# A change to a kernel

A Trainium2 kernel in Tile for eight cores. Each change is traced through the code before it is run; then its result is given, and at the end why.

## The inputs

From the reference program:

~~~python
D_MODEL = 1024
BATCH = 1
SEQ = 256
DEPTH = 2
EPS = 1e-6
HEAD_DIM = 64
ATT_HEADS = 4
ATT_WIDTH = ATT_HEADS * HEAD_DIM
DILATED_PATTERNS = ((128, 1), (512, 4), (2048, 16))
ATT_BLOCK = 128
REL_BUCKETS = 32
REL_MAX_DISTANCE = 2048
GLA_HEADS = 4
GLA_DK = 64
GLA_DV = 128
GLA_RANK = 16
GLA_TAU = 16.0
GLA_CHUNK = 64
CONV_CH = 256
CONV_WIDTH = 3
MIX_WIDTH = ATT_WIDTH + GLA_HEADS * GLA_DV + CONV_CH
SPLIT_SIZES = (ATT_WIDTH, ATT_WIDTH, ATT_WIDTH,
               GLA_HEADS * GLA_DK, GLA_HEADS * GLA_DK,
               GLA_HEADS * GLA_DV, GLA_HEADS * GLA_DV,
               GLA_RANK,
               CONV_CH, CONV_CH, CONV_CH)
IN_COLS = 3 * ATT_WIDTH + 2 * GLA_HEADS * GLA_DK + 2 * GLA_HEADS * GLA_DV + GLA_RANK + 3 * CONV_CH
FFN_DENSE = 2816
N_EXPERTS = 8
TOP_K = 2
FFN_EXPERT = 3584
N_DENSE = (DEPTH + 1) // 2
N_MOE = DEPTH // 2
kernel_name = "hybrid_dilated_gla_shortconv_moe"
_drawn_inputs = setup_float32
def setup_float32(seed: int = 0) -> dict:
    key = jax.random.key(0)
    ks = jax.random.split(key, 20)
    f32 = jnp.float32
    def nrm(k, shape, fan_in):
        return jax.random.normal(k, shape, f32) * fan_in ** -0.5
    def gain(k, shape):
        return 1.0 + 0.02 * jax.random.normal(k, shape, f32)
    return {
        "x": jax.random.normal(ks[0], (BATCH, SEQ, D_MODEL), f32),
        "w_mix_in": nrm(ks[1], (DEPTH, D_MODEL, IN_COLS), D_MODEL),
        "w_mix_out": nrm(ks[2], (DEPTH, MIX_WIDTH, D_MODEL), MIX_WIDTH),
        "g_mix": gain(ks[3], (DEPTH, D_MODEL)),
        "rel_bias": 0.2 * jax.random.normal(ks[4], (REL_BUCKETS, ATT_HEADS), f32),
        "gla_w_gate": nrm(ks[5], (DEPTH, GLA_RANK, GLA_HEADS * GLA_DK), GLA_RANK),
        "gla_b_gate": 0.1 * jax.random.normal(ks[6], (DEPTH, GLA_HEADS * GLA_DK), f32),
        "gla_g_norm": gain(ks[7], (DEPTH, GLA_DV)),
        "conv_w": nrm(ks[8], (DEPTH, CONV_WIDTH, CONV_CH), CONV_WIDTH),
        "g_ffn": gain(ks[9], (DEPTH, D_MODEL)),
        "ffn_w1": nrm(ks[10], (N_DENSE, D_MODEL, FFN_DENSE), D_MODEL),
        "ffn_w3": nrm(ks[11], (N_DENSE, D_MODEL, FFN_DENSE), D_MODEL),
        "ffn_w2": nrm(ks[12], (N_DENSE, FFN_DENSE, D_MODEL), FFN_DENSE),
        "moe_router": nrm(ks[13], (N_MOE, D_MODEL, N_EXPERTS), D_MODEL),
        "moe_w1": nrm(ks[14], (N_MOE, N_EXPERTS, D_MODEL, FFN_EXPERT), D_MODEL),
        "moe_w3": nrm(ks[15], (N_MOE, N_EXPERTS, D_MODEL, FFN_EXPERT), D_MODEL),
        "moe_w2": nrm(ks[16], (N_MOE, N_EXPERTS, FFN_EXPERT, D_MODEL), FFN_EXPERT),
        "g_final": gain(ks[17], (D_MODEL,)),
    }
def setup_float32(seed=0):
    import zlib
    import numpy as np
    out = dict(_drawn_inputs(seed))
    spreads = {}
    factors = {}
    for name, (base, spread) in spreads.items():
        noise = np.random.default_rng([zlib.crc32(name.encode()), seed]).standard_normal(out[name].shape)
        drawn = base * np.exp(spread * noise) if base else spread * noise
        out[name] = __import__('jax').numpy.asarray(drawn.astype(out[name].dtype))
    for name, factor in factors.items():
        out[name] = (out[name] * factor).astype(out[name].dtype)
    return out
def setup_inputs():
    return {k: jnp.asarray(v).astype(jnp.bfloat16) for k, v in setup_float32(0).items()}
~~~

## The kernel

This version passes the check below.

~~~python
import contextlib
import math
import numpy as np
import concourse.bass as bass
from concourse import mybir
F32 = mybir.dt.float32
F16 = mybir.dt.float16
BF = mybir.dt.bfloat16
ACT = mybir.ActivationFunctionType
ALU = mybir.AluOpType
AX = mybir.AxisListType
ENG = mybir.EngineType
GROUP = [list(range(8))]
EPS = 1e-6
CAP = 96
REST = 160
RING = 28
WARM = 6
N_START = 3
N_FFN = 6
N_MIX = 15
MESH = ("core_a", "core_b", "hbm")
PAIR = ("core_a", "core_b")
def input_shard_spec():
    return {
        "w_mix_out": (None, None, MESH),
        "rel_bias": (None, PAIR),
        "gla_w_gate": (None, None, PAIR),
        "gla_b_gate": (None, PAIR),
        "conv_w": (None, None, PAIR),
        "g_ffn": (None, MESH),
        "g_final": (MESH,),
        "ffn_w1": (None, None, MESH),
        "ffn_w3": (None, None, MESH),
        "ffn_w2": (None, MESH, None),
        "moe_router": (None, MESH, None),
        "moe_w1": (None, MESH, None, None),
        "moe_w3": (None, MESH, None, None),
        "moe_w2": (None, MESH, None, None),
    }
def _bucket(d):
    max_exact = 16
    if d < max_exact:
        return d
    r = np.float32(np.log(np.float32(d) / np.float32(max_exact))) / np.float32(math.log(2048 / max_exact))
    return min(max_exact + int(np.float32(r) * np.float32(16)), 31)
def _tables():
    onehot = np.zeros((32, 384), np.float16)
    lnm = np.full((1, 384), -1e30, np.float32)
    for u in range(384):
        d = 255 - u
        if d < 0:
            continue
        m = (1 if d <= 128 else 0) + (1 if d % 4 == 0 else 0) + (1 if d % 16 == 0 else 0)
        if m:
            onehot[_bucket(d), u] = 1
            lnm[0, u] = math.log(m)
    s, t = np.arange(128)[:, None], np.arange(256)[None, :]
    half = np.concatenate([np.eye(128), s < t[:, :128], s <= t % 128], axis=1).astype(np.float16)
    flip = np.eye(128, dtype=np.float32)[::-1].copy()
    return onehot, lnm, half, flip
def kernel(tc, ins, outs):
    nc = tc.nc
    V, A, P, T, S = nc.vector, nc.scalar, nc.gpsimd, nc.tensor, nc.sync
    onehot_np, lnm_np, half_np, flip_np = _tables()
    with contextlib.ExitStack() as st:
        sb = st.enter_context(tc.sbuf_pool(name="sb", bufs=1))
        mw = st.enter_context(tc.sbuf_pool(name="mw", bufs=RING))
        ps = st.enter_context(tc.psum_pool(name="ps", bufs=8))
        st.enter_context(tc.manual_schedule(engines={ENG.PE, ENG.SP, ENG.Activation, ENG.DVE}))
        def tile(name, shape, dt=F32, bufs=1):
            return sb.tile(shape, dt, name=name, tag=name, bufs=bufs)
        def big(dt=F16):
            return sb.tile([128, 2048], dt, name="big", tag="big", bufs=4)
        def big8():
            return big().rearrange("p (r t) -> p r t", r=8)
        def tmp(n=256, p=128):
            return sb.tile([128, 258], F32, name="tmp", tag="tmp", bufs=12)[0:p, 0:n]
        def ring(k):
            return mw.tile([128, 2048], BF, name="w", tag="w").rearrange("p (k f) -> p k f", k=k)
        def spare():
            return mw.tile([128, 2048], F16, name="w16", tag="w")
        def bank(dt=F32):
            return ps.tile([128, 512 if dt == F32 else 1024], dt, name="bank", tag="bank", bufs=8)
        def act(out, in_, func, bias=0.0, scale=1.0):
            return A.activation(out=out, in_=in_, func=func, bias=bias, scale=scale)
        def ts(out, in0, s1, op0, s2=None, op1=None, eng=V):
            if op1 is None:
                return eng.tensor_scalar(out=out, in0=in0, scalar1=s1, scalar2=None, op0=op0)
            return eng.tensor_scalar(out=out, in0=in0, scalar1=s1, scalar2=s2, op0=op0, op1=op1)
        def tt(out, in0, in1, op, eng=V):
            return eng.tensor_tensor(out=out, in0=in0, in1=in1, op=op)
        def stt(out, in0, scalar, in1, op0, op1, eng=V):
            return eng.scalar_tensor_tensor(out=out, in0=in0, scalar=scalar, in1=in1, op0=op0, op1=op1)
        def const(name, arr, dt, q=A):
            t = tile(name, list(arr.shape), dt)
            q.dma_start(out=t[:], in_=nc.inline_tensor(arr, name="tab_" + name)[:, :])
            return t
        def xbuf(name, shape, dt=F16):
            t = tile(name, shape, dt)
            shared.append(t[:])
            return t[:]
        shared = []
        mg = xbuf("xa", [128, 8, 256])
        hTb = hr = xbuf("xb", [128, 8, 256])
        recv = xbuf("xc", [128, 8, 256])
        yr2 = recv[0:80]
        sall = xbuf("sall", [8, 256], BF)
        la = xbuf("la", [128, 8, 18], F32)
        yr = xbuf("yr", [CAP, 8, 128])
        sa = xbuf("sa", [128, 8, 2], F32)
        cc = st.enter_context(tc.collective(replica_groups=GROUP, shared_outs=shared, sems=14))
        sems = list(cc.sems)
        A.preload_act_table_set("natural_log_exp_and_others")
        x_rows = big(BF).rearrange("p (t d) -> p t d", t=2)
        xin = ins["x"][0].rearrange("(t p) d -> p t d", p=128)
        for t in range(2):
            S.dma_start(out=x_rows[:, t, :], in_=xin[:, t, :])
        gm_b = tile("gm_b", [128, 8], BF)
        rb_b = tile("rb_b", [32, 1], BF)
        vec_b = tile("vec_b", [128, 40], BF)
        vec = tile("vec", [128, 40], F32)
        wg = tile("wg", [128, 2, 64], BF)
        bg_b = tile("bg_b", [128, 2], BF)
        with nc.allow_non_contiguous_dma(reason="small vectors"):
            A.dma_start(out=gm_b[:], in_=ins["g_mix"][0].rearrange("(k p) -> p k", p=128))
            half = const("half", half_np, F16)
            P.dma_start(out=wg[64:80], in_=ins["gla_w_gate"].rearrange("l r c -> r l c"))
            for p0 in (0, 64):
                P.dma_start(out=bg_b[p0 : p0 + 64, :], in_=ins["gla_b_gate"].rearrange("l p -> p l"))
            onehot = const("onehot", onehot_np, F16, P)
            P.dma_start(out=rb_b[:], in_=ins["rel_bias"][:, :])
            lnm = const("lnm", lnm_np, F32, P)
        vec2_b = tile("vec2_b", [128, 40], BF)
        vec2 = tile("vec2", [128, 40], F32)
        def small(col, n, src, p0=0, p1=128):
            vec_b_ = vec_b if 10 <= col < 20 else vec2_b
            with nc.allow_non_contiguous_dma(reason="small vectors"):
                S.dma_start(out=vec_b_[p0:p1, col : col + n], in_=src)
        ident, strict, causal = half[:, 0:128], half[:, 128:256], half[:, 256:512]
        pid = S.partition_id()
        j = S.snap(pid // 2)
        par = S.snap(pid % 2)
        offs = {}
        vpid = V.partition_id()
        vpar = V.snap(vpid % 2, min_val=0, max_val=1)
        def load_mix_in(l, gate=None):
            w = tile("wmix", [128, 8, 400], BF)
            wi = ins["w_mix_in"][l].rearrange("(k p) f -> p k f", p=128)
            for dst, even, odd, n in (
                (320, 1344 + 128 * j, 2576 + 64 * j, 64),
                (384, 2304, 2304, 16),
                (0, 768 + 64 * j, 64 * j, 64),
                (64, 1024 + 64 * j, 256 + 64 * j, 64),
                (128, 1792 + 128 * j, 2320 + 64 * j, 64),
                (192, 1856 + 128 * j, 2832 + 64 * j, 64),
                (256, 1280 + 128 * j, 512 + 64 * j, 64),
            ):
                if n == 16:
                    col = even
                else:
                    if dst not in offs:
                        offs[dst] = nc.s_assert_within(S.snap(even * (1 - par) + odd * par), 0, 3024, skip_runtime_bounds_check_because="a column offset of w_mix_in for some core")
                    col = offs[dst]
                load(w[:, :, dst : dst + n], wi[:, :, bass.ds(col, n)], gate)
            return w
        def load_mix_out(l, gate=None):
            w = tile("wout", [128, 8, 128], BF)
            src = ins["w_mix_out"][l]
            load(w[:, 0:8:2], src[256:768, :].rearrange("(r p) d -> p r d", p=128), gate)
            load(w[64:128, 1:8:2], src[0:256, :].rearrange("(r p) d -> p r d", p=64), gate)
            load(w[0:64, 1:8:2], src[768:1024, :].rearrange("(r p) d -> p r d", p=64), gate)
            return w
        def load(dst, src, gate=None):
            d = S.dma_start(out=dst, in_=src)
            if gate is not None:
                tc.add_manual_dep(
                    d.ins, gate.ins.name,
                    mybir.DependencyInfo(mybir.DependencyClass.Sync, mybir.DependencyReason.DATA),
                    reason="paced load",
                )
        def moe_loads():
            while True:
                for g in range(-1, 15):
                    for m, u in ((1, g + 1), (3, g), (2, g - 1)):
                        if 0 <= u < 14:
                            f = slice(256 * u, 256 * u + 256)
                            if m == 2:
                                t = ring(2)
                                yield (m, u), t, ins["moe_w2"][0, 0][f, :].rearrange("(k p) f -> p k f", p=128)
                            else:
                                t = ring(8)
                                src = ins["moe_w1" if m == 1 else "moe_w3"][0, 0][:, f]
                                yield (m, u), t, src.rearrange("(k p) f -> p k f", p=128)
        moe_iter = moe_loads()
        units = {}
        halves = []
        def prefetch(n, gate=None):
            for _ in range(n):
                if not halves:
                    if len(units) == 42:
                        return
                    key, t, src = next(moe_iter)
                    units[key] = t
                    h = t.shape[1] // 2
                    halves.extend([(t[:, 0:h], src[:, 0:h]), (t[:, h:], src[:, h:])])
                load(*halves.pop(0), gate)
        V.memset(vec_b[:], 0.0)
        V.memset(vec2_b[:], 0.0)
        ones16 = tile("ones16", [128, 512], F16)
        V.memset(ones16[:], 1.0)
        eps = tile("eps", [128, 1])
        V.memset(eps[:], EPS)
        onesb = tile("onesb", [128, 128], BF)
        V.memset(onesb[:], 1.0)
        onesf = tile("onesf", [128, 128], F32)
        V.memset(onesf[:], 1.0)
        def warm(n):
            b = bank()
            for _ in range(n):
                T.matmul(b[:], lhsT=ones16[:, 0:128], rhs=ones16[:], start=True, stop=True)
        warm(5)
        identb = tile("identb", [128, 128], BF)
        V.tensor_copy(identb[:], ident)
        gm = tile("gm", [128, 8])
        V.tensor_copy(gm[:], gm_b[:])
        bgf = tile("bgf", [128, 2])
        hn = tile("hn", [128, 2])
        halfneg = tile("halfneg", [128, 1])
        bscr = nc.dram_tensor("bias_rows", [1, 384], F32)
        bh = tmp()
        rb16 = tile("rb16", [32, 1], F16)
        brow_s = tile("brow_s", [1, 384])
        flip = tile("flip", [128, 128])
        def bias_row():
            V.tensor_copy(rb16[:], rb_b[:])
            brow = bank()
            T.matmul(brow[0:1, 0:384], lhsT=rb16[:], rhs=onehot[:], start=True, stop=True)
            tt(brow_s[:], brow[0:1, 0:384], lnm[:], ALU.add)
        wm = [load_mix_in(0), None]
        G, C = slice(0, 64), slice(64, 128)
        cg = tile("cg", [128, 256], F16)
        junk = tile("junk", [128, 1024], BF)
        ssx = tile("ssx", [128, 2])
        A.activation(out=junk[:], in_=x_rows[:, 0, :], func=ACT.Square, accum_out=ssx[:, 0:1])
        A.activation(out=junk[:], in_=x_rows[:, 1, :], func=ACT.Square, accum_out=ssx[:, 1:2])
        hT0 = big8()
        for k in range(8):
            tp = bank(BF)
            for t in range(2):
                T.transpose(tp[:, 128 * t : 128 * t + 128], x_rows[:, t, 128 * k : 128 * k + 128], identb[:])
            if k in (0, 1, 3, 5, 7):
                ts(hT0[:, k, :], tp[:, 0:256], gm[:, k : k + 1], ALU.mult)
            else:
                act(hT0[:, k, :], tp[:, 0:256], ACT.Copy, scale=gm[:, k : k + 1])
        rx = tile("rx", [128, 2])
        act(rx[:], ssx[:], ACT.Ln, bias=eps[:], scale=1.0 / 1024)
        act(rx[:], rx[:], ACT.Exp, scale=-0.5)
        V.tensor_copy(bgf[:], bg_b[:])
        V.memset(hn[:, 0:1], -0.5)
        V.memset(hn[:, 1:2], 0.0)
        V.tensor_copy(halfneg[:], hn[:, bass.ds(vpar, 1)])
        V.memset(cg[C], 1.0)
        dgs = [tmp(128), tmp(128)]
        for t in range(2):
            ts(dgs[t], ident, rx[:, t : t + 1], ALU.mult)
        bias_row()
        xT = tile("xT", [128, 256])
        rbc0 = tmp()
        wdiag = tile("wdiag", [64, 2, 3, 64], F16)
        bias = tile("bias", [128, 256])
        identf = tile("identf", [128, 128])
        def rstd0():
            rb = bank()
            for t in range(2):
                T.matmul(rb[:, 128 * t : 128 * t + 128], lhsT=onesf[:], rhs=dgs[t], start=True, stop=True)
            V.tensor_copy(rbc0, rb[:, 0:256])
            return rbc0
        def extra0():
            V.tensor_copy(vec[:], vec_b[:])
            for l in range(2):
                for i in range(3):
                    c = 14 + 3 * l + i
                    ts(wdiag[:, l, i, :], half[0:64, 0:64], vec[0:64, c : c + 1], ALU.mult, eng=P)
            bflip = bank()
            T.matmul(bflip[:, 0:256], lhsT=flip[:], rhs=bh, start=True, stop=True)
            act(bias[:], bflip[:, 0:256], ACT.Copy)
        def residual0():
            xob = tile("xob", [128, 2, 128], BF)
            V.tensor_copy(xob[:], x_rows[:, :, bass.ds(128 * vpid, 128)])
            tpx = bank(BF)
            for t in range(2):
                T.transpose(tpx[:, 128 * t : 128 * t + 128], xob[:, t, :], identb[:])
            V.tensor_copy(xT[:], tpx[:, 0:256])
            V.tensor_copy(identf[:], ident)
        small(12, 2, ins["gla_g_norm"].rearrange("l p -> p l"))
        small(14, 6, ins["conv_w"].rearrange("l w p -> p (l w)"), 0, 64)
        S.dma_start(out=flip[:], in_=nc.inline_tensor(flip_np, name="tab_flip")[:, :])
        S.dma_start(out=bscr[:, :], in_=brow_s[:])
        wo = [load_mix_out(0), None]
        small(8, 2, ins["g_ffn"].rearrange("l p -> p l"))
        small(20, 1, ins["g_mix"][1, bass.ds(128 * pid, 128)].rearrange("(p o) -> p o", o=1))
        small(21, 1, ins["g_final"].rearrange("(p o) -> p o", o=1))
        small(24, 8, ins["moe_router"][0])
        S.dma_start(out=bh, in_=bass.AP(bscr, 0, [[1, 128], [1, 256]]))
        fw = {}
        for name in ("ffn_w1", "ffn_w3"):
            for h in range(2):
                t = mw.tile([128, 2048], BF, name="w", tag="w")[:, 0:1408].rearrange("p (k f) -> p k f", k=4)
                load(t, ins[name][0, 512 * h : 512 * h + 512, :].rearrange("(k p) f -> p k f", p=128))
                fw[name, h] = t
        fw2 = [ring(2), ring(2)]
        load(fw2[0], ins["ffn_w2"][0, 0:256, :].rearrange("(k p) f -> p k f", p=128))
        load(fw2[1][0:96, 0, :], ins["ffn_w2"][0, 256:352, :])
        prefetch(N_START)
        def gather(pairs):
            got = []
            for d, src_, pat in pairs:
                sem = sems.pop(0)
                got.append((sem, cc.remote_dma_broadcast_einops(d, src_, remote_sem=sem, repeat=pat), d))
            for sem, inc, d in got:
                cc.wait_inc(sem, inc, acquire=[d])
        def alltoall(dst, src_):
            sem = sems.pop(0)
            inc = cc.remote_dma_broadcast_einops(dst, src_, remote_sem=sem, rearrange="R p S f -> S p R f")
            cc.wait_inc(sem, inc, acquire=[dst])
        E36 = math.exp(36.0)
        def mix(l, hT, rstd, rcol, extra=None):
            w = wm[l]
            def proj(c0, m):
                b = bank()
                for k in range(8):
                    T.matmul(b[0:m, 0:256], lhsT=w[:, k, c0 : c0 + m], rhs=hT[:, k, :], start=(k == 0), stop=(k == 7))
                return b
            def blocks(c0):
                b = bank()
                for t in range(2):
                    for k in range(8):
                        T.matmul(
                            b[64 * t : 64 * t + 64, 0:128],
                            lhsT=w[:, k, c0 : c0 + 64],
                            rhs=hT[:, k, 128 * t : 128 * t + 128],
                            start=(k == 0),
                            stop=(k == 7),
                        )
                return b
            up = tile("up", [64, 258], F16)
            P.memset(up[:, 0:2], 0.0)
            pv = bank()
            for k in range(8):
                T.matmul(pv[0:80, 0:256], lhsT=w[:, k, 320:400], rhs=hT[:, k, :], start=(k == 0), stop=(k == 7))
                if k == 5:
                    rbc = rstd()
            pvs = tile("pvs", [80, 256], F16)
            stt(pvs[:], pv[0:80, 0:256], 1.0, rbc[0:80], ALU.mult, ALU.mult)
            rb2 = tmp(128)
            V.tensor_copy(rb2[G], rbc[G, 0:128])
            V.tensor_copy(rb2[C], rbc[C, 128:256])
            pq = blocks(0)
            qa = tile("qa", [128, 128], F16)
            stt(qa[:], pq[:, 0:128], 0.125, rb2, ALU.mult, ALU.mult)
            zb = bank()
            for t, p in ((0, G), (1, C)):
                T.matmul(zb[p, 0:128], lhsT=wg[64:80, l, :], rhs=pvs[64:80, 128 * t : 128 * t + 128], start=True, stop=True)
            az, mz, cum, dd = (tmp(128) for _ in range(4))
            bg = bgf[:, l : l + 1]
            act(az, zb[:, 0:128], ACT.Abs, bias=bg)
            act(az, az, ACT.Exp, scale=-1.0)
            act(az, az, ACT.Ln, bias=1.0)
            pk = blocks(64)
            ts(mz, zb[:, 0:128], bg, ALU.add, 0.0, ALU.min)
            ka = tile("ka", [128, 128], F16)
            stt(ka[:], pk[:, 0:128], 1.0, rb2, ALU.mult, ALU.mult)
            kd = tile("kd", [128, 128], F16)
            V.tensor_copy(kd[C], ka[G])
            pc = proj(128, 128)
            sb_ = bank()
            T.matmul(sb_[:, 0:128], lhsT=qa[C], rhs=kd[C], start=True, stop=True)
            T.matmul(sb_[:, 128:256], lhsT=qa[C], rhs=ka[C], start=True, stop=True)
            sb0 = bank()
            T.matmul(sb0[:, 0:128], lhsT=qa[G], rhs=ka[G], start=True, stop=True)
            vb = [bank(), bank()]
            def values(t):
                for k in range(8):
                    T.matmul(
                        vb[t][:, 0:128],
                        lhsT=hT[:, k, 128 * t : 128 * t + 128],
                        rhs=w[:, k, 256:384],
                        start=(k == 0),
                        stop=(k == 7),
                    )
            values(0)
            V.tensor_tensor_scan(out=cum, data0=mz, data1=az, initial=0.0, op0=ALU.add, op1=ALU.subtract)
            ts(dd, cum, cum[:, 63:64], ALU.subtract, -576.0, ALU.max)
            rd = tile("rd", [128, 1])
            ts(rd[G], cum[G, 127:128], 1.0 / 16, ALU.mult)
            c_sb = tile("c_sb", [128, 256], F32)
            stt(c_sb[:], pc[:, 0:256], 1.0, rbc, ALU.mult, ALU.mult)
            ek, eq, ex, kt, qt = (tmp(128) for _ in range(5))
            act(ek, dd, ACT.Exp, scale=-1.0 / 16)
            act(eq, dd, ACT.Exp, scale=1.0 / 16)
            act(ex[G], cum[G], ACT.Exp, scale=-1.0 / 16, bias=rd[G])
            act(ex[C], cum[C], ACT.Exp, scale=1.0 / 16)
            stt(kt, ek, 1.0 / E36, ka[:], ALU.max, ALU.mult)
            stt(qt, eq, E36, qa[:], ALU.min, ALU.mult)
            kl = tile("kl", [128, 128], F16)
            ql = tile("ql", [128, 128], F16)
            tt(kl[C], ka[G], ex[G], ALU.mult, eng=P)
            tt(ql[C], qa[C], ex[C], ALU.mult, eng=P)
            ab, ab0 = bank(), bank()
            T.matmul(ab0[:, 0:128], lhsT=kt[G], rhs=qt[G], start=True, stop=True)
            T.matmul(ab[:, 0:128], lhsT=kt[C], rhs=qt[C], start=True, stop=True)
            values(1)
            abx = bank()
            T.matmul(abx[:, 0:128], lhsT=kl[C], rhs=ql[C], start=True, stop=True)
            e2 = tmp()
            act(e2, c_sb[:], ACT.Exp, scale=-1.0)
            v_sb = tile("v_sb", [128, 2, 128], F16)
            act(v_sb[:, 0, :], vb[0][:, 0:128], ACT.Copy, scale=rcol()[:, 0:1])
            lg = tile("lg", [128, 384])
            mx = tile("mx", [128, 2])
            sm = tile("sm", [128, 2])
            pr = tile("pr", [128, 384], F16)
            at = tile("at", [128, 384], F16)
            parts = ((0, 0, 256, sb_), (1, 256, 128, sb0))
            def logits():
                for t, c, n, src in parts:
                    V.tensor_tensor_reduce(
                        out=lg[:, c : c + n], in0=src[:, 0:n], in1=bias[:, 256 - n : 256], scale=1.0, scalar=-3e38,
                        op0=ALU.add, op1=ALU.max, accum_out=mx[:, t : t + 1],
                    )
                ts(mx[:], mx[:], -1.0, ALU.mult)
            def probs(i):
                for t, c, n, _ in parts[i : i + 1]:
                    A.activation(
                        out=pr[:, c : c + n], in_=lg[:, c : c + n], func=ACT.Exp, bias=mx[:, t : t + 1], accum_out=sm[:, t : t + 1]
                    )
            if l:
                logits()
            tt(at[:, 0:128], ab0[:, 0:128], causal[:, 0:128], ALU.mult)
            tt(at[:, 128:256], ab[:, 0:128], causal[:, 0:128], ALU.mult)
            V.tensor_copy(at[:, 256:384], abx[:, 0:128])
            tt(up[:, 2:258], c_sb[G], c_sb[C], ALU.mult)
            act(e2, e2, ACT.Ln, bias=1.0)
            if l:
                probs(0)
            act(v_sb[:, 1, :], vb[1][:, 0:128], ACT.Copy, scale=rcol()[:, 1:2])
            if l:
                probs(1)
            act(e2, e2, ACT.Exp, scale=-1.0)
            ob = bank()
            T.matmul(ob[:, 0:128], lhsT=v_sb[:, 0, 0:128], rhs=at[:, 0:128], start=True, stop=True)
            T.matmul(ob[:, 128:256], lhsT=v_sb[:, 1, 0:128], rhs=at[:, 128:256], start=True, stop=False)
            T.matmul(ob[:, 128:256], lhsT=v_sb[:, 0, 0:128], rhs=at[:, 256:384], start=False, stop=True)
            if extra is not None:
                extra()
                logits()
                probs(0)
                probs(1)
            V.reciprocal(out=sm[:], in_=sm[:])
            for t, c, n, _ in parts:
                ts(pr[:, c : c + n], pr[:, c : c + n], sm[:, t : t + 1], ALU.mult)
            osq = tile("osq", [128, 256], BF)
            act(osq[:], ob[:, 0:256], ACT.Square)
            yb = bank()
            for i in range(3):
                T.matmul(yb[G, 0:256], lhsT=wdiag[:, l, i, :], rhs=up[:, i : i + 256], start=(i == 0), stop=(i == 2))
            sqb = bank()
            T.matmul(sqb[:, 0:256], lhsT=onesb[:], rhs=osq[:], start=True, stop=True)
            ptb = bank(F16)
            for i in range(3):
                T.transpose(ptb[:, 128 * i : 128 * i + 128], pr[:, 128 * i : 128 * i + 128], ident)
            pt = tile("pt", [128, 384], F16)
            V.tensor_copy(pt[:], ptb[:, 0:384])
            oa = yb
            T.matmul(oa[C, 0:128], lhsT=v_sb[:, 0, 0:64], rhs=pt[:, 256:384], start=True, stop=True)
            T.matmul(oa[C, 128:256], lhsT=v_sb[:, 0, 0:64], rhs=pt[:, 0:128], start=True, stop=False)
            T.matmul(oa[C, 128:256], lhsT=v_sb[:, 1, 0:64], rhs=pt[:, 128:256], start=False, stop=True)
            sg, rg = tmp(), tmp()
            both = tile("both", [128, 2, 256])
            P.tensor_copy(cg[G], pvs[G, :])
            tt(sg, c_sb[:], e2, ALU.mult, eng=P)
            stt(both[:, 0], ob[:, 0:256], vec[:, 12 + l : 13 + l], sg, ALU.mult, ALU.mult)
            act(rg, sqb[:, 0:256], ACT.Ln, bias=eps[:], scale=1.0 / 128)
            act(rg, rg, ACT.Exp, scale=halfneg[:])
            tt(both[:, 1], yb[:, 0:256], cg[:], ALU.mult)
            mixed = tile("mixed", [128, 256], F16)
            ready = tt(mixed[:], both[:, bass.ds(vpar, 1), :].rearrange("p a t -> p (a t)"), rg, ALU.mult)
            if not l:
                V.tensor_copy(vec2[:], vec2_b[:])
                residual0()
            warm(9 if l else 3)
            return mixed, ready
        def residual(b, t=slice(0, 256)):
            T.matmul(b, lhsT=identf[:], rhs=xT[:, t], start=True, stop=False)
        def outproj(l, mixed, ready, n):
            b = bank()
            residual(b[:, 0:256])
            gather([(mg, mixed[:], "R p f -> S p R f")])
            prefetch(n, ready)
            for k in range(8):
                T.matmul(b[:, 0:256], lhsT=wo[l][:, k, :], rhs=mg[:, k, :], start=False, stop=(k == 7))
            return b
        def share_h(b, gcol, after):
            xg = tile("xg", [128, 256], F16)
            warm(3)
            ts(xg[:], b[:, 0:256], vec2[:, gcol : gcol + 1], ALU.mult)
            sq = tile("sq", [128, 256], BF)
            act(sq[:], b[:, 0:256], ACT.Square)
            sb1 = bank()
            T.matmul(sb1[0:1, 0:256], lhsT=onesb[:, 0:1], rhs=sq[:], start=True, stop=True)
            srow = tile("srow", [1, 256], BF)
            ready = V.tensor_copy(srow[:], sb1[0:1, 0:256])
            V.tensor_copy(xT[:], b[:, 0:256])
            warm(5)
            hT = hTb
            gather([(hT, xg[:], "R p f -> S p R f"), (sall, srow[:], "R p f -> S (R p) f")])
            after(ready)
            rr = tile("rr", [128, 258])
            def rstd(cols=True):
                rb = bank()
                T.matmul(rb[:, 0:256], lhsT=onesb[0:8, :], rhs=sall, start=True, stop=True)
                for t in range(2 if cols else 0):
                    T.matmul(
                        rb[:, 256 + t : 257 + t], lhsT=sall[:, 128 * t : 128 * t + 128], rhs=onesb[0:8, 0:1], start=True, stop=True
                    )
                n = 258 if cols else 256
                act(rr[:, 0:n], rb[:, 0:n], ACT.Ln, bias=eps[:], scale=1.0 / 1024)
                act(rr[:, 0:n], rr[:, 0:n], ACT.Exp, scale=-0.5)
                return rr[:, 0:256]
            return hT, rstd, (lambda: rr[:, 256:258])
        def combine(part, n, ready):
            warm(10)
            alltoall(recv, part)
            prefetch(n, ready)
            b = bank()
            residual(b[:, 0:256])
            for k in range(8):
                T.matmul(b[:, 0:256], lhsT=ident, rhs=recv[:, k, :], start=False, stop=(k == 7))
            return b
        def after_mix0(ready):
            wm[1] = load_mix_in(1, ready)
            wo[1] = load_mix_out(1, ready)
            prefetch(N_FFN, ready)
        mixed, ready = mix(0, hT0, rstd0, lambda: rx, extra=extra0)
        hT, rstd, rcol = share_h(outproj(0, mixed, ready, 3), 8, after_mix0)
        gT = tile("gT", [128, 3, 256], F16)
        rbc = rstd(False)
        fts = ((0, 128), (128, 128), (256, 96))
        pend = None
        for f, (f0, m) in enumerate(fts):
            b1, b3 = bank(), bank()
            for b, w in ((b1, "ffn_w1"), (b3, "ffn_w3")):
                for k in range(8):
                    T.matmul(
                        b[0:m, 0:256], lhsT=fw[w, k // 4][:, k % 4, f0 : f0 + m], rhs=hT[:, k, :], start=(k == 0), stop=(k == 7)
                    )
            a1, a3, s1 = tmp(), tmp(), tmp()
            tt(a1[0:m], b1[0:m, 0:256], rbc[0:m], ALU.mult)
            act(s1[0:m], a1[0:m], ACT.Exp, scale=-1.0)
            act(s1[0:m], s1[0:m], ACT.Ln, bias=1.0)
            act(s1[0:m], s1[0:m], ACT.Exp, scale=-1.0)
            if pend is not None:
                pend()
            tt(a3[0:m], b3[0:m, 0:256], rbc[0:m], ALU.mult)
            tt(a3[0:m], a3[0:m], a1[0:m], ALU.mult)
            def pend(m=m, f=f, s1=s1, a3=a3):
                tt(gT[0:m, f, :], s1[0:m], a3[0:m], ALU.mult)
        pend()
        part = big8()
        pbs = [bank() for _ in range(4)]
        for f0, f1 in ((0, 1), (1, 2), (2, 3)):
            for r in range(8):
                for f in range(f0, f1):
                    m = fts[f][1]
                    T.matmul(
                        pbs[r // 2][:, 256 * (r % 2) : 256 * (r % 2) + 256],
                        lhsT=fw2[f // 2][0:m, f % 2, 128 * r : 128 * r + 128],
                        rhs=gT[0:m, f, :],
                        start=(f == 0 and r % 2 == 0),
                        stop=(f == 2 and r % 2 == 1),
                    )
        for r in range(0, 8, 2):
            dst = part[:, r : r + 2, :].rearrange("p a b -> p (a b)")
            if r % 4 == 0:
                ready = V.tensor_copy(dst, pbs[r // 2][:])
            else:
                act(dst, pbs[r // 2][:], ACT.Copy)
        hT, rstd, rcol = share_h(combine(part, 3, ready), 20, lambda ready: prefetch(N_MIX, ready))
        mixed, ready = mix(1, hT, rstd, rcol)
        wrg = tile("wrg", [128, 8])
        ts(wrg[:], vec2[:, 24:32], vec2[:, 9:10], ALU.mult)
        iota = tile("iota", [128, 256])
        P.iota(iota[:], pattern=[[1, 256]], base=1, channel_multiplier=0, allow_small_or_imprecise_dtypes=True)
        b = outproj(1, mixed, ready, 3)
        xg = tile("xg", [128, 256], F16)
        V.tensor_copy(xT[:], b[:, 0:256])
        act(xg[:], b[:, 0:256], ACT.Copy, scale=vec2[:, 9:10])
        sq = tile("sq", [128, 256], BF)
        act(sq[:], b[:, 0:256], ACT.Square)
        lb = bank()
        for t in range(2):
            T.matmul(lb[:, 9 * t : 9 * t + 8], lhsT=xT[:, 128 * t : 128 * t + 128], rhs=wrg[:], start=True, stop=True)
        for t in range(2):
            T.matmul(lb[:, 9 * t + 8 : 9 * t + 9], lhsT=sq[:, 128 * t : 128 * t + 128], rhs=onesb[:, 0:1], start=True, stop=True)
        tp = bank(F16)
        for t in range(2):
            T.transpose(tp[:, 128 * t : 128 * t + 128], xg[:, 128 * t : 128 * t + 128], ident)
        lp = tile("lp", [128, 18])
        V.tensor_copy(lp[:], lb[:, 0:18])
        xr = tile("xr", [128, 256], F16)
        hr_ready = act(xr[:], tp[:, 0:256], ACT.Copy)
        warm(WARM)
        gather([(la, lp[:], "R p f -> S p R f"), (hr, xr[:], "R p f -> S p R f")])
        ls = tile("ls", [128, 2, 9])
        V.tensor_reduce(
            out=ls[:].rearrange("p a b -> p (a b)"), in_=la.rearrange("p r c -> p c r"), axis=AX.X, op=ALU.add
        )
        r0 = tile("r0", [128, 2])
        act(r0[:], ls[:, :, 8], ACT.Ln, bias=eps[:], scale=1.0 / 1024)
        act(r0[:], r0[:], ACT.Exp, scale=-0.5)
        top = tile("top", [128, 2, 8])
        for t in range(2):
            V.max(out=top[:, t, :], in_=ls[:, t, 0:8])
        logit = ls[:, :, 0:8]
        bc8 = lambda ap: ap.to_broadcast([128, 2, 8])
        sel = tile("sel", [128, 2, 8])
        tt(sel[:], logit, bc8(top[:, :, 1:2]), ALU.is_ge)
        sel16 = tile("sel16", [128, 2, 8], F16)
        V.tensor_copy(sel16[:], sel[:])
        pb = bank()
        T.matmul(pb[:, 0:16], lhsT=strict, rhs=sel16[:].rearrange("p a b -> p (a b)"), start=True, stop=False)
        T.matmul(pb[:, 8:16], lhsT=ones16[:, 0:128], rhs=sel16[:, 0, :], start=False, stop=True)
        T.matmul(pb[0:1, 16:24], lhsT=ones16[:, 0:1], rhs=sel16[:, 0, :], start=True, stop=False)
        T.matmul(pb[0:1, 16:24], lhsT=ones16[:, 0:1], rhs=sel16[:, 1, :], start=False, stop=True)
        pos = tile("pos", [128, 2, 8])
        stt(pos[:], pb[:, 0:16].rearrange("p (a b) -> p a b", a=2), 1.0, sel[:], ALU.add, ALU.mult)
        own = tile("own", [128, 2])
        V.tensor_copy(own[:], pos[:, :, bass.ds(vpid, 1)].rearrange("p a b -> p (a b)"))
        dif = tile("dif", [128, 2, 9])
        def weights_of_experts():
            cmax = tile("cmax", [1, 1])
            V.tensor_reduce(out=cmax[:], in_=pb[0:1, 16:24], axis=AX.X, op=ALU.max)
            V.tensor_copy(cnt[:], cmax[:])
            tt(dif[:, :, 0:8], logit, bc8(top[:, :, 0:1]), ALU.subtract)
            tt(dif[:, :, 8:9], top[:, :, 1:2], top[:, :, 0:1], ALU.subtract)
            tt(dif[:], dif[:], r0[:].unsqueeze(2).to_broadcast([128, 2, 9]), ALU.mult)
            act(dif[:], dif[:], ACT.Exp)
        def weights_of_experts2():
            den = tile("den", [128, 2, 1])
            ts(den[:], dif[:, :, 8:9], 1.0, ALU.add)
            V.reciprocal(out=den[:], in_=den[:])
            tt(wt[:], dif[:, :, 0:8], bc8(den[:]), ALU.mult)
        cnt = tile("cnt", [1, 1], mybir.dt.int32)
        wt = tile("wt", [128, 2, 8])
        def slot_weights(base, c, t):
            sw = tile("sw", [128, 8, max(CAP, 80)], F16, bufs=2)[:, :, 0:c]
            for e in range(8):
                ts(sw[:, e, :], iota[:, base : base + c], pos[:, t, e : e + 1], ALU.is_equal, wt[:, t, e : e + 1], ALU.mult, eng=P)
            return sw
        def flip_weights(sw, c, t, swT):
            b = bank(F16)
            for e in range(8):
                T.transpose(b[0:c, 128 * e : 128 * e + 128], sw[:, e, :], ident)
            dst = swT[0:c, t].rearrange("p e k -> p (e k)")
            if t:
                act(dst, b[0:c, :], ACT.Copy)
            else:
                V.tensor_copy(dst, b[0:c, :])
        def scatter_rows(base, c):
            swT = spare().rearrange("p (t e k) -> p t e k", t=2, e=8)
            for t in range(2):
                flip_weights(slot_weights(base, c, t), c, t, swT)
            return swT
        def moe_pass(base, cap, weights, outs_, aside=()):
            sx = tile("sx", [128, 2, REST], F16)[:, :, 0:cap]
            for t in range(2):
                ts(sx[:, t, :], iota[:, base : base + cap], own[:, t : t + 1], ALU.is_equal, r0[:, t : t + 1], ALU.mult)
            hs = big()[:, 0 : 8 * cap].rearrange("p (a b) -> p a b", a=8)
            per = 512 // cap // 2 * 2
            for r in range(0, 8, per):
                n = min(per, 8 - r)
                b = bank()
                for i in range(n):
                    for t in range(2):
                        T.matmul(
                            b[:, cap * i : cap * i + cap],
                            lhsT=hr[:, r + i, 128 * t : 128 * t + 128],
                            rhs=sx[:, t, :],
                            start=(t == 0),
                            stop=(t == 1),
                        )
                src = b[:, 0 : n * cap].rearrange("p (a b) -> p a b", a=n)
                if r // per % 2 == 0:
                    V.tensor_copy(hs[:, r : r + n, :], src)
                else:
                    act(hs[:, r : r + n, :], src, ACT.Copy)
            slots = [(0, cap)] if cap <= 128 else [(0, cap // 2), (cap // 2, cap // 2)]
            yb = [[bank(), bank()] for _ in slots]
            gets = {}
            n = 2 * cap
            def first(b, w):
                for i in range(2):
                    for k in range(8):
                        T.matmul(
                            b[:, cap * i : cap * i + cap],
                            lhsT=w[:, k, 128 * i : 128 * i + 128],
                            rhs=hs[:, k, :],
                            start=(k == 0),
                            stop=(k == 7),
                        )
            def gate(g):
                b = bank()
                first(b, weights[1, g])
                se = tile("se", [128, 2 * REST], F32, bufs=2)[:, 0:n]
                act(se, b[:, 0:n], ACT.Exp, scale=-1.0)
                act(se, se, ACT.Ln, bias=1.0)
                act(se, se, ACT.Exp, scale=-1.0)
                tt(se, se, b[:, 0:n], ALU.mult)
                return se
            def up_proj(g, se):
                b = bank()
                first(b, weights[3, g])
                ge = tile("ge", [128, 2 * REST], F16, bufs=3)[:, 0:n]
                tt(ge, se, b[:, 0:n], ALU.mult)
                gets[g] = ge.rearrange("p (a b) -> p a b", a=2)
            def second(g):
                for h in range(2):
                    for (c0, c), b in zip(slots, yb):
                        for i in range(2):
                            T.matmul(
                                b[h][0:c, :],
                                lhsT=gets[g][:, i, c0 : c0 + c],
                                rhs=weights[2, g][:, i, 512 * h : 512 * h + 512],
                                start=(g == 0 and i == 0),
                                stop=(g == 13 and i == 1),
                            )
            se = gate(0)
            for g in range(14):
                ahead = gate(g + 1) if g < 13 else None
                if g in aside:
                    aside[g]()
                up_proj(g, se)
                if g:
                    second(g - 1)
                se = ahead
            second(13)
            for (c0, c), b, y in zip(slots, yb, outs_):
                V.tensor_copy(y[:, 0:4, :], b[0][0:c, :].rearrange("p (r d) -> p r d", r=4))
                act(y[:, 4:8, :], b[1][0:c, :].rearrange("p (r d) -> p r d", r=4), ACT.Copy)
        def residual_rows(b):
            for t in range(2):
                T.matmul(
                    b[:, 128 * t : 128 * t + 128], lhsT=xT[:, 128 * t : 128 * t + 128], rhs=identf[:], start=(t == 0), stop=False
                )
        def add_up(b, terms):
            for t in range(2):
                for n, (swT, y, c) in enumerate(terms):
                    for e in range(8):
                        T.matmul(
                            b[:, 128 * t : 128 * t + 128],
                            lhsT=swT[0:c, t, e, :],
                            rhs=y[:, e, :],
                            start=False,
                            stop=(t == 1 and n == len(terms) - 1 and e == 7),
                        )
        gbc = tile("gbc", [128, 128])
        dgf = tile("dgf", [128, 128])
        def final_gain():
            ts(dgf[:], ident, vec2[:, 21:22], ALU.mult)
        def final_gain2():
            b = bank()
            T.matmul(b[:, 0:128], lhsT=onesf[:], rhs=dgf[:], start=True, stop=True)
            act(gbc[:], b[:, 0:128], ACT.Copy)
        sws = []
        def more_weights():
            weights_of_experts2()
            sws.extend(slot_weights(0, CAP, t) for t in range(2))
            sws.append(nc.values_load(cnt[0:1, 0:1], min_val=0, max_val=256))
        swT = big().rearrange("p (t e k) -> p t e k", t=2, e=8)
        prefetch(84, hr_ready)
        ys = tile("ys", [CAP, 8, 128], F16)
        moe_pass(
            0, CAP, units, [ys], {
                1: weights_of_experts,
                2: more_weights,
                4: final_gain,
                5: final_gain2,
                7: lambda: flip_weights(sws[0], CAP, 0, swT),
                10: lambda: flip_weights(sws[1], CAP, 1, swT),
            }
        )
        xb = bank()
        residual_rows(xb)
        warm(5)
        alltoall(yr, ys[:])
        with tc.If(sws[2] < CAP + 1) as fits:
            add_up(xb, [(swT, yr, CAP)])
        with fits.Else():
            again = {}
            for _ in range(42):
                key, t, src = next(moe_iter)
                load(t, src)
                again[key] = t
            ys2 = spare()[0:80].rearrange("p (s f) -> p s f", s=8)
            moe_pass(CAP, REST, again, [ys2[:, :, 0:128], ys2[:, :, 128:256]])
            alltoall(yr2, ys2)
            more = [(scatter_rows(CAP + 80 * n, 80), yr2[:, :, 128 * n : 128 * n + 128], 80) for n in range(2)]
            add_up(xb, more + [(swT, yr, CAP)])
        x2 = xb[:, 0:256].rearrange("p (a b) -> p a b", a=2)
        sp = tile("sp", [128, 2])
        xg2 = tile("xg2", [128, 2, 128], F16)
        for t in range(2):
            A.activation(out=junk[:, 0:128], in_=x2[:, t, :], func=ACT.Square, accum_out=sp[:, t : t + 1])
        tt(xg2[:], x2, gbc[:].unsqueeze(1).to_broadcast([128, 2, 128]), ALU.mult)
        hr2 = mg.rearrange("p r (a d) -> p (r a d)", a=2).rearrange("p (a r d) -> p a r d", a=2, r=8)
        gather([(sa, sp[:], "R p f -> S p R f")] + [(hr2[:, t], xg2[:, t, :], "R p f -> S p R f") for t in range(2)])
        s2 = tile("s2", [128, 2])
        V.tensor_reduce(out=s2[:], in_=sa.rearrange("p r c -> p c r"), axis=AX.X, op=ALU.add)
        act(s2[:], s2[:], ACT.Ln, bias=eps[:], scale=1.0 / 1024)
        act(s2[:], s2[:], ACT.Exp, scale=-0.5)
        of = big(BF).rearrange("p (t d) -> p t d", t=2)
        for t in range(2):
            for h in range(2):
                ts(
                    of[:, t, 512 * h : 512 * h + 512].rearrange("p (r d) -> p r d", r=4),
                    hr2[:, t, 4 * h : 4 * h + 4, :],
                    s2[:, t : t + 1],
                    ALU.mult,
                )
                q = A if h else S
                q.dma_start(
                    out=outs[0][0, 128 * t : 128 * t + 128, 512 * h : 512 * h + 512], in_=of[:, t, 512 * h : 512 * h + 512]
                )
~~~

## The check

Each version is built for the chip and then run in the instruction-level simulator with its race detector on. The run must end, and the outputs must be finite and agree with the reference within bounds. A version can fail by a data race, a semaphore race, a deadlock, NaN or inf, wrong values, a read of memory that it has not written, or a refusal by the build. The simulator fills memory that was never written with NaN and refuses most reads of bytes that still belong to an earlier tile. Tile gives a tile its slot at its first write; tiles of one tag take their slots in the order in which the code first writes them, while other ready work may be reordered; a deadlock over slots is found when the kernel is built.

## Change 1, to the kernel above

~~~diff
--- before.py
+++ after.py
@@ -18,7 +18,7 @@
 WARM = 6
 N_START = 3
 N_FFN = 6
-N_MIX = 15
+N_MIX = 14
 MESH = ("core_a", "core_b", "hbm")
 PAIR = ("core_a", "core_b")
 def input_shard_spec():
@@ -264,7 +264,6 @@
         dgs = [tmp(128), tmp(128)]
         for t in range(2):
             ts(dgs[t], ident, rx[:, t : t + 1], ALU.mult)
-        bias_row()
         xT = tile("xT", [128, 256])
         rbc0 = tmp()
         wdiag = tile("wdiag", [64, 2, 3, 64], F16)
@@ -275,6 +274,7 @@
             for t in range(2):
                 T.matmul(rb[:, 128 * t : 128 * t + 128], lhsT=onesf[:], rhs=dgs[t], start=True, stop=True)
             V.tensor_copy(rbc0, rb[:, 0:256])
+            bias_row()
             return rbc0
         def extra0():
             V.tensor_copy(vec[:], vec_b[:])
@@ -296,19 +296,21 @@
         small(12, 2, ins["gla_g_norm"].rearrange("l p -> p l"))
         small(14, 6, ins["conv_w"].rearrange("l w p -> p (l w)"), 0, 64)
         S.dma_start(out=flip[:], in_=nc.inline_tensor(flip_np, name="tab_flip")[:, :])
-        S.dma_start(out=bscr[:, :], in_=brow_s[:])
         wo = [load_mix_out(0), None]
         small(8, 2, ins["g_ffn"].rearrange("l p -> p l"))
         small(20, 1, ins["g_mix"][1, bass.ds(128 * pid, 128)].rearrange("(p o) -> p o", o=1))
         small(21, 1, ins["g_final"].rearrange("(p o) -> p o", o=1))
         small(24, 8, ins["moe_router"][0])
-        S.dma_start(out=bh, in_=bass.AP(bscr, 0, [[1, 128], [1, 256]]))
         fw = {}
         for name in ("ffn_w1", "ffn_w3"):
             for h in range(2):
                 t = mw.tile([128, 2048], BF, name="w", tag="w")[:, 0:1408].rearrange("p (k f) -> p k f", k=4)
                 load(t, ins[name][0, 512 * h : 512 * h + 512, :].rearrange("(k p) f -> p k f", p=128))
                 fw[name, h] = t
+                if h == 0 and name == "ffn_w1":
+                    S.dma_start(out=bscr[:, :], in_=brow_s[:])
+                elif name == "ffn_w1":
+                    S.dma_start(out=bh, in_=bass.AP(bscr, 0, [[1, 128], [1, 256]]))
         fw2 = [ring(2), ring(2)]
         load(fw2[0], ins["ffn_w2"][0, 0:256, :].rearrange("(k p) f -> p k f", p=128))
         load(fw2[1][0:96, 0, :], ins["ffn_w2"][0, 256:352, :])
@@ -452,11 +454,14 @@
             T.matmul(ob[:, 0:128], lhsT=v_sb[:, 0, 0:128], rhs=at[:, 0:128], start=True, stop=True)
             T.matmul(ob[:, 128:256], lhsT=v_sb[:, 1, 0:128], rhs=at[:, 128:256], start=True, stop=False)
             T.matmul(ob[:, 128:256], lhsT=v_sb[:, 0, 0:128], rhs=at[:, 256:384], start=False, stop=True)
+            warm(2)
             if extra is not None:
                 extra()
                 logits()
                 probs(0)
                 probs(1)
+                V.tensor_copy(vec2[:], vec2_b[:])
+                residual0()
             V.reciprocal(out=sm[:], in_=sm[:])
             for t, c, n, _ in parts:
                 ts(pr[:, c : c + n], pr[:, c : c + n], sm[:, t : t + 1], ALU.mult)
@@ -467,6 +472,7 @@
                 T.matmul(yb[G, 0:256], lhsT=wdiag[:, l, i, :], rhs=up[:, i : i + 256], start=(i == 0), stop=(i == 2))
             sqb = bank()
             T.matmul(sqb[:, 0:256], lhsT=onesb[:], rhs=osq[:], start=True, stop=True)
+            warm(2)
             ptb = bank(F16)
             for i in range(3):
                 T.transpose(ptb[:, 128 * i : 128 * i + 128], pr[:, 128 * i : 128 * i + 128], ident)
@@ -486,32 +492,40 @@
             tt(both[:, 1], yb[:, 0:256], cg[:], ALU.mult)
             mixed = tile("mixed", [128, 256], F16)
             ready = tt(mixed[:], both[:, bass.ds(vpar, 1), :].rearrange("p a t -> p (a t)"), rg, ALU.mult)
-            if not l:
-                V.tensor_copy(vec2[:], vec2_b[:])
-                residual0()
-            warm(9 if l else 3)
+            warm(7 if l else 5)
             return mixed, ready
-        def residual(b, t=slice(0, 256)):
-            T.matmul(b, lhsT=identf[:], rhs=xT[:, t], start=True, stop=False)
+        H = (slice(0, 128), slice(128, 256))
+        def column_sums(terms):
+            b = [bank(), bank()]
+            for t in range(2):
+                T.matmul(b[t][:, 0:128], lhsT=identf[:], rhs=xT[:, H[t]], start=True, stop=False)
+            yield
+            for t in range(2):
+                for k in range(8):
+                    lhsT, rhs = terms(k)
+                    T.matmul(b[t][:, 0:128], lhsT=lhsT, rhs=rhs[:, H[t]], start=False, stop=(k == 7))
+            yield [x[:, 0:128] for x in b]
         def outproj(l, mixed, ready, n):
-            b = bank()
-            residual(b[:, 0:256])
+            sums = column_sums(lambda k: (wo[l][:, k, :], mg[:, k, :]))
+            next(sums)
             gather([(mg, mixed[:], "R p f -> S p R f")])
             prefetch(n, ready)
-            for k in range(8):
-                T.matmul(b[:, 0:256], lhsT=wo[l][:, k, :], rhs=mg[:, k, :], start=False, stop=(k == 7))
-            return b
+            return next(sums)
         def share_h(b, gcol, after):
             xg = tile("xg", [128, 256], F16)
             warm(3)
-            ts(xg[:], b[:, 0:256], vec2[:, gcol : gcol + 1], ALU.mult)
+            gain = vec2[:, gcol : gcol + 1]
+            ts(xg[:, H[0]], b[0], gain, ALU.mult)
+            act(xg[:, H[1]], b[1], ACT.Copy, scale=gain)
             sq = tile("sq", [128, 256], BF)
-            act(sq[:], b[:, 0:256], ACT.Square)
+            for t in range(2):
+                act(sq[:, H[t]], b[t], ACT.Square)
             sb1 = bank()
             T.matmul(sb1[0:1, 0:256], lhsT=onesb[:, 0:1], rhs=sq[:], start=True, stop=True)
             srow = tile("srow", [1, 256], BF)
             ready = V.tensor_copy(srow[:], sb1[0:1, 0:256])
-            V.tensor_copy(xT[:], b[:, 0:256])
+            for t in range(2):
+                V.tensor_copy(xT[:, H[t]], b[t])
             warm(5)
             hT = hTb
             gather([(hT, xg[:], "R p f -> S p R f"), (sall, srow[:], "R p f -> S (R p) f")])
@@ -531,13 +545,11 @@
             return hT, rstd, (lambda: rr[:, 256:258])
         def combine(part, n, ready):
             warm(10)
+            sums = column_sums(lambda k: (ident, recv[:, k, :]))
+            next(sums)
             alltoall(recv, part)
             prefetch(n, ready)
-            b = bank()
-            residual(b[:, 0:256])
-            for k in range(8):
-                T.matmul(b[:, 0:256], lhsT=ident, rhs=recv[:, k, :], start=False, stop=(k == 7))
-            return b
+            return next(sums)
         def after_mix0(ready):
             wm[1] = load_mix_in(1, ready)
             wo[1] = load_mix_out(1, ready)
@@ -594,10 +606,12 @@
         P.iota(iota[:], pattern=[[1, 256]], base=1, channel_multiplier=0, allow_small_or_imprecise_dtypes=True)
         b = outproj(1, mixed, ready, 3)
         xg = tile("xg", [128, 256], F16)
-        V.tensor_copy(xT[:], b[:, 0:256])
-        act(xg[:], b[:, 0:256], ACT.Copy, scale=vec2[:, 9:10])
         sq = tile("sq", [128, 256], BF)
-        act(sq[:], b[:, 0:256], ACT.Square)
+        for t in range(2):
+            V.tensor_copy(xT[:, H[t]], b[t])
+            act(xg[:, H[t]], b[t], ACT.Copy, scale=vec2[:, 9:10])
+        for t in range(2):
+            act(sq[:, H[t]], b[t], ACT.Square)
         lb = bank()
         for t in range(2):
             T.matmul(lb[:, 9 * t : 9 * t + 8], lhsT=xT[:, 128 * t : 128 * t + 128], rhs=wrg[:], start=True, stop=True)
~~~

### Trace

1. Hunks in order.
 - `N_MIX` goes from 15 to 14: half-unit loads into tag `w`.
 - `bias_row()` leaves its place after the `dgs` loop. It touches `rb16`, one bank and `brow_s`.
 - `bias_row()` is called inside `rstd0`, after the copy to `rbc0`.
 - Two SP transfers, `bscr` from `brow_s` and `bh` from `bscr`, move into the `fw` loop.
 - `mix` gains two `warm(2)` calls, one bank each. The `vec2` copy and `residual0()` move up under `extra`. The tail warms become 7 or 5.
 - `column_sums` replaces the single accumulation bank with two, in `outproj` and `combine`.
 - `share_h` and the last residual block read two banks by halves `H`.

2. `N_MIX`. `prefetch(n)` pops halves from `halves`, and the later `prefetch(84, hr_ready)` stops at `if len(units) == 42: return`. Are units lost with 14? The halves before that call are 3, 3, 6, 3, 14 and 3, which is 32, or 16 whole units. The call then issues the other 52 halves and returns. Fewer early loads cannot fill the 28 slots sooner, so this closes.

3. `bias_row` moved. Its body is `V.tensor_copy(rb16[:], rb_b[:])`, a matmul to `brow[0:1, 0:384]`, then `tt(brow_s[:], brow[0:1, 0:384], lnm[:], ALU.add)`. That last line is the only writer of `brow_s` in the file. Who calls it now? Only `rstd0`, whose definition executes nothing. `rstd0` is passed in `mix(0, hT0, rstd0, lambda: rx, extra=extra0)` and called there by `if k == 5: rbc = rstd()`.

4. The SP transfers. Running the Python body in order: the `dgs` loop; definitions of `rstd0`, `extra0`, `residual0`; the `small(12...)` and `small(14...)` loads; the `flip` load; `load_mix_out(0)`; four `small` calls; then the `fw` loop. First trip, name `ffn_w1`, h = 0: the weight half is loaded, then `S.dma_start(out=bscr[:, :], in_=brow_s[:])` is traced. Second trip, h = 1: the `elif` traces `S.dma_start(out=bh, in_=bass.AP(bscr, 0, [[1, 128], [1, 256]]))`. The `ffn_w3` trips, h = 0 and 1, add neither. Afterwards come `fw2`, `prefetch(N_START)`, and many function definitions. Only then is `mix(0, ...)` called.

5. Is there a write of `brow_s` traced before the read in step 4? `brow_s = tile("brow_s", [1, 384])` only names the tile, and a slot arrives with the first write. No memset covers it: the memsets name `vec_b`, `vec2_b`, `ones16`, `eps`, `onesb`, `onesf`, `hn`, `cg`, and later `up`. So the transfer reads 384 fp32 of a tile with no writer so far.

6. Might dependency tracking put the transfer behind the later `tt`? Dependencies are taken per instruction as it is traced, from the access history of the tile. At the transfer, that history is empty, so no read-after-write edge exists. When `tt` is traced inside `mix`, the earlier read makes it a write-after-read: the write waits for the transfer, the opposite of the intent. SP is also among the engines under `manual_schedule`, and nothing printed moves the transfer past `mix`. Finding: the row read is memory that was never written, on every schedule.

7. What follows it downstream: `bscr` receives the unwritten row, `bh` its shifted windows, and `extra0` multiplies `flip` by `bh` into `bflip` and `bias`. With NaN fill, layer 0's logits would be NaN. That is a later symptom of the same read.

8. Other operands of the moved block. `brow` takes a bank while `pv` is an open group. Does its `start=True` clear `pv`'s bits? It is a separate tile from `bank()`, and two live tiles never share a bank, so the zero region, which the Trainium skill's PSUM page limits to one bank and the written quadrants, stays apart. This closes.

9. The `vec2` copy and `residual0` moved. The writers of `vec2_b` are `small(8...)`, `small(20...)`, `small(21...)`, `small(24...)` and the memset, all traced before `mix`. `xT` and `identf` are written before `next(sums)` in `outproj`. `extra` is None for l = 1, so the old `if not l` condition is kept. `tpx` is one more bank, released by its copy. This closes.

10. The new warms. Each call takes one bank, with 5 or 2 complete matmuls and no reader. After `ob`, the earlier `pv`, `pq`, `zb`, `pk`, `pc`, `ab`, `ab0`, `abx` and `vb` have their readers already issued. Live there are `ob`, and for layer 0 `sb_` and `sb0`; adding `bflip`, `tpx` and a warm stays within eight. No cycle is seen.

11. `column_sums`. For t = 0 and t = 1: `start=True` of `identf` by `xT[:, H[t]]` into its own bank, then after the yield k = 0 to 7 with `stop` at 7. Separate banks mean neither start clears the other. Shapes: lhsT [128, 128], rhs [128, 128], output [128, 128]. `next(sums)` twice hits the two yields, and the second returns the list. In `outproj` the lambda reads `mg` only after the gather's `acquire`. In `combine`, `recv` is read after `alltoall`. Does `xT` get overwritten too early? In `share_h`, `V.tensor_copy(xT[:, H[t]], b[t])` depends on the stopped group that read it. This closes.

12. `share_h` halves. DVE writes `xg[:, 0:128]` and ACT writes `xg[:, 128:256]`, reading different banks `b[0]` and `b[1]`. Later, ACT squares `b[0]` and DVE copies it: a same-bank pair on two engines, which the Trainium skill's PSUM page calls a collision when unordered. They fall on one PSUM tile, and Tile orders any same-bank pair of two engines. The same holds in the last residual block, where `V.tensor_copy` and `act` both read `b[t]`. The scale `vec2[:, gcol : gcol + 1]` is a [128, 1] pointer operand, legal on both engines. This closes.

13. Weighing. The re-split sums and moved residual hold up. The certain fault is the SP transfer from `brow_s`, traced in the first `fw` trip while its sole writer is traced in `mix(0, ...)`. It would be met early, before any NaN could reach a logit, and does not depend on timing. The forecast is a refused read of unwritten memory, with NaN as the weaker alternative if the read itself were let through.

Verdict before the run: it reads memory that it has not written, or goes out of bounds (chance of passing: 3 in 100).

### Result

The version read memory that it had not written, or went out of bounds.

~~~text
concourse.bass_interp.WorkerFailure: Worker process crashed during simulation: 1 (exit code 1), 2 (exit code 1), 3 (exit code 1), 4 (exit code 1), 5 (exit code 1), 6 (exit code 1), 7 (exit code 1), 8 (exit code 1)
Worker 1 raised RuntimeError: Attempt to read data for sbuf tensor brow_s_167 (id: 36) accessed memory that's uninitialized
(The other workers' errors are in this exception's `raised`, and on stderr.)
~~~

## Trying a fix

Step 5 found it: `brow_s_167` (id 36) is `brow_s`, read by the SP transfer in the `fw` loop before its only writer. Workers 1 to 8 all crash; worker 1's text names it. Both transfers must be traced after `bias_row()`; following it inside `rstd0` keeps the deferral.

~~~diff
--- before.py
+++ after.py
@@ -276,4 +276,6 @@
             V.tensor_copy(rbc0, rb[:, 0:256])
             bias_row()
+            S.dma_start(out=bscr[:, :], in_=brow_s[:])
+            S.dma_start(out=bh, in_=bass.AP(bscr, 0, [[1, 128], [1, 256]]))
             return rbc0
         def extra0():
@@ -308,8 +310,4 @@
                 load(t, ins[name][0, 512 * h : 512 * h + 512, :].rearrange("(k p) f -> p k f", p=128))
                 fw[name, h] = t
-                if h == 0 and name == "ffn_w1":
-                    S.dma_start(out=bscr[:, :], in_=brow_s[:])
-                elif name == "ffn_w1":
-                    S.dma_start(out=bh, in_=bass.AP(bscr, 0, [[1, 128], [1, 256]]))
         fw2 = [ring(2), ring(2)]
         load(fw2[0], ins["ffn_w2"][0, 0:256, :].rearrange("(k p) f -> p k f", p=128))
~~~

The `tt` into `brow_s`, the store to `bscr` and the load of `bh` are now traced in that order, all before `extra0` reads `bh`. The SP loads ahead take few of the 28 ring slots, so none waits on `mix`. `bh` becomes the fourth `tmp` tile of 12, and at most seven of the eight banks are live in `mix`. A fault hidden in the split sums or moved residual remains the smaller risk. Chance of passing: 90 in 100.

The patched version passed the check.

The run confirms that the patched version passes the whole check, though it was not run on a chip. The patch cures the fault: writer, store and load are traced in the order the data needs. It gives up the place of the two transfers between the `fw` loads. They now follow all those loads and `prefetch(N_START)` on SP, and later SP loads queue behind them. Restoring the early `bias_row()` call would be another place to mend. No hunk was tested alone.

## Why change 1 failed

Tile builds dependencies from a tile's access history in traced order, so a read is ordered only after writes traced before it, and a later write becomes a write after that read. Before the change, the direct `bias_row()` call stood ahead of both transfers and protected them.

A chip would be harmed too: leftover SBUF bytes would pass through `bscr` and `bh` into `bias`, which both layers' logits add. This was not run on a chip.

The trace in hindsight. Steps 3 to 6 decided it, and they hold.

Step 10 is false in "with 5 or 2 complete matmuls": the tail is `warm(7 if l else 5)`, so the counts are 2, 5 and 7. This does not touch the finding.

The halves in step 2 recount to 32, leaving 52 of 84. The first result settles step 6's question whether anything moves the transfer behind the write, and step 13's choice between a refused read and NaN. The patched version keeps the split sums, new warms and moved residual of steps 9 to 12, and passes with them.

To carry over. When a change moves a tile's only writer into a function that is called later, find where that call happens in traced order and check that every instruction or transfer that reads the tile is traced after it.
